# A change to a kernel

A Trainium2 kernel in Tile for eight cores. Each change is traced through the code before it is run; then its result is given, and at the end why.

## The inputs

From the reference program:

~~~python
D_MODEL = 1024
BATCH = 1
SEQ = 256
DEPTH = 2
N_A = DEPTH // 2
N_B = DEPTH - N_A
FOX_HEADS = 16
FOX_HEAD_DIM = D_MODEL // FOX_HEADS
DIFF_HEADS = 8
DIFF_HEAD_DIM = D_MODEL // (2 * DIFF_HEADS)
DIFF_V_DIM = 2 * DIFF_HEAD_DIM
N_EXPERTS = 16
N_GROUPS = 4
EXPERTS_PER_GROUP = N_EXPERTS // N_GROUPS
TOP_K = 2
D_EXPERT = 512
Q_BLOCK = 128
DEEPNORM_ALPHA = (2 * DEPTH) ** 0.25
DEEPNORM_BETA = (8 * DEPTH) ** -0.25
LN_EPS = 1e-5
NEG_INF = -1e30
kernel_name = "yoco_fox_diffattn_grouped_moe_deepnorm_adaln"
~~~

The reference program's inputs, by name, type and shape, before any split over the cores:

~~~text
x: bfloat16 [1, 256, 1024]
c: bfloat16 [1, 1024]
ada_w: bfloat16 [2, 1024, 6144]
ada_b: bfloat16 [2, 6144]
ln_attn_g: bfloat16 [2, 1024]
ln_attn_b: bfloat16 [2, 1024]
ln_ffn_g: bfloat16 [2, 1024]
ln_ffn_b: bfloat16 [2, 1024]
fox_w_in: bfloat16 [1, 1024, 3088]
fox_b_f: bfloat16 [1, 16]
fox_w_o: bfloat16 [1, 1024, 1024]
kv_ada_w: bfloat16 [1024, 2048]
kv_ada_b: bfloat16 [2048]
kv_w: bfloat16 [1024, 2048]
diff_w_q: bfloat16 [1, 1024, 1024]
diff_lambda: bfloat16 [1, 4, 64]
diff_norm_g: bfloat16 [1, 128]
diff_w_o: bfloat16 [1, 1024, 1024]
router_w: bfloat16 [1024, 16]
router_b: bfloat16 [16]
moe_w_gate: bfloat16 [2, 16, 1024, 512]
moe_w_up: bfloat16 [2, 16, 1024, 512]
moe_w_down: bfloat16 [2, 16, 512, 1024]
~~~

## The kernel

This version passes the check below.

~~~python
import math
import ml_dtypes
import numpy as np
import concourse.bass as bass
from concourse import mybir
BF = mybir.dt.bfloat16
F32 = mybir.dt.float32
HF = mybir.dt.float16
ALU = mybir.AluOpType
ACT = mybir.ActivationFunctionType
AX = mybir.AxisListType
GROUPS = [list(range(8))]
EIGHT = ("core_a", "core_b", "hbm")
ALPHA = (2 * 2) ** 0.25
EPS = 1e-5
LAM_INIT = 0.8 - 0.6 * math.exp(-0.3 * 1)
def input_shard_spec():
    return {
        "c": (None, EIGHT),
        "ada_w": (None, EIGHT, None),
        "kv_ada_w": (EIGHT, None),
        "fox_w_o": (None, EIGHT, None),
        "diff_w_q": (None, None, EIGHT),
        "diff_w_o": (None, EIGHT, None),
        "moe_w_gate": (None, EIGHT, None, None),
        "moe_w_up": (None, EIGHT, None, None),
        "moe_w_down": (None, EIGHT, None, None),
    }
def _consts():
    i = np.arange(128)
    ident = np.eye(128, dtype=np.float32)
    tri = (i[:, None] <= i[None, :]).astype(np.float32)
    neg = np.where(i[None, :] <= i[:, None], 0.0, -1e30).astype(np.float32)
    selp = (i[:, None] % 16 == np.arange(16)[None, :]).astype(np.float32)
    sel = np.zeros((128, 196), np.float32)
    sel[i, 67 + 4 * (i % 16)] = 1.0
    ones = np.ones((128, 128), np.float32)
    cb = np.concatenate([ident, tri, ones, neg, selp], axis=1)
    blk = (i[:, None] // 4 == i[None, :] // 4).astype(np.float32) / 1024.0
    cf = np.concatenate([blk, ident], axis=1).astype(np.float32)
    slopes = 2.0 ** (-8.0 * np.arange(1, 9) / 8)
    kb = (slopes[:, None] * np.arange(256)[None, :]).astype(np.float32)
    bf = ml_dtypes.bfloat16
    return cb.astype(bf), sel.astype(bf), cf, kb.astype(bf)
def kernel(tc, ins, outs):
    nc = tc.nc
    consts = [nc.inline_tensor(a, name=n) for a, n in zip(_consts(), ("cst_b", "cst_s", "cst_f", "cst_k"))]
    pid = nc.sync.partition_id()
    E = mybir.EngineType
    with (
        tc.sbuf_pool(name="sb", bufs=1) as P,
        tc.sbuf_pool(name="wk", bufs=2) as W,
        tc.sbuf_pool(name="b4", bufs=3) as B4,
        tc.psum_pool(name="ps", bufs=4) as PS,
        tc.psum_pool(name="pa", bufs=4) as PA,
        tc.manual_schedule(engines={E.PE, E.Activation, E.DVE, E.SP}),
    ):
        _body(tc, nc, ins, outs[0], consts, pid, P, W, B4, PS, PA)
def _body(tc, nc, ins, out, consts, pid, P, W, B4, PS, PA):
    cb_d, cs_d, cf_d, kb_d = consts
    def sb(name, shape, dt=F32, tag=None):
        return P.tile(shape, dt, name=name, tag=tag or name)
    def b4(name, shape, dt=BF):
        return B4.tile(shape, dt, name=name, tag="b4")
    def wk(tag, shape, dt=F32):
        return W.tile(shape, dt, name=tag, tag=tag)
    def ps(shape, dt=F32):
        return PS.tile(shape, dt, name="ps", tag="ps")
    def pa(shape, dt=F32):
        return PA.tile(shape, dt, name="pa", tag="pa")
    mm = nc.tensor.matmul
    V, S, G = nc.vector, nc.scalar, nc.gpsimd
    loads = []
    gate = [None]
    def after(i, j, why):
        tc.add_manual_dep(i.ins, j.ins.name, mybir.DependencyInfo(mybir.DependencyClass.Sync, mybir.DependencyReason.DATA), reason=why)
    def ld(out, in_, depth=None):
        i = nc.sync.dma_start(out=out, in_=in_)
        if gate[0] is not None:
            after(i, gate[0], "load after milestone")
            gate[0] = None
        elif depth and len(loads) >= depth:
            after(i, loads[-depth], "bounded load queue")
        loads.append(i)
        return i
    def lds(pieces, n, depth=None, milestone=None):
        if milestone is not None:
            gate[0] = milestone
        for o, i in pieces[:n]:
            ld(o, i, depth)
        del pieces[:n]
    def allgather(dst, src, name):
        with tc.collective(replica_groups=GROUPS, shared_outs=[dst], sems=1, stream=name) as cc:
            (r,) = cc.sems
            inc = cc.remote_dma_broadcast_einops(dst, src, remote_sem=r, repeat="R p f -> S p R f")
            cc.wait_inc(r, inc, acquire=[dst])
    def alltoall(dst, src, name, pat, **sizes):
        with tc.collective(replica_groups=GROUPS, shared_outs=[dst], sems=1, stream=name) as cc:
            (r,) = cc.sems
            inc = cc.remote_dma_broadcast_einops(dst, src, remote_sem=r, rearrange=pat, sizes=sizes)
            cc.wait_inc(r, inc, acquire=[dst])
    def bc(col):
        return col.unsqueeze(2).to_broadcast([128, 8, 32])
    S.preload_act_table_set("natural_log_exp_and_others")
    cb = sb("cb", [128, 528], BF)
    c_col = sb("c_col", [128, 1], BF)
    ada0a = b4("ada0a", [128, 2048])
    prm = sb("prm", [128, 128], BF)
    prm2 = sb("prm2", [128, 128], BF)
    xs = b4("xs", [128, 2, 1024])
    wrm = sb("wrm", [128, 512], HF)
    V.memset(wrm[:], 0.0)
    V.memset(prm2[64:128, :], 0.0)
    with nc.allow_non_contiguous_dma(reason="128 elements"):
        ld(c_col[:], ins["c"][:, :].rearrange("o p -> p o"))
    ld(ada0a[:], ins["ada_w"][0, :, 0:2048])
    ld(cb[:], cb_d[:, :])
    ld(xs[:], ins["x"][0].rearrange("(t p) d -> p t d", p=128))
    ld(prm[0:96, :], ins["ada_b"][:, :].rearrange("l (k p) -> (l k) p", p=128))
    ld(prm[96:112, :], ins["kv_ada_b"][:].rearrange("(k p) -> k p", p=128))
    fw = ins["fox_w_in"][0].rearrange("(k p) n -> p k n", p=128)
    wf = sb("wf", [128, 8, 2], BF)
    with nc.allow_non_contiguous_dma(reason="two columns"):
        ld(wf[:], fw[:, :, bass.ds(pid * 2 + 3072, 2)])
    ident, tri, tri_ones = cb[:, 0:128], cb[:, 128:256], cb[:, 128:384]
    ones, neg, selp = cb[:, 256:384], cb[:, 384:512], cb[:, 512:528]
    ones_k = sb("ones_k", [128, 128], HF)
    V.memset(ones_k[:], 1.0 / 1024)
    epsc = sb("epsc", [128, 1])
    G.memset(epsc[:], EPS)
    def warm(n, pool=None):
        w = (pool or ps)([128, 512])
        for _ in range(n):
            mm(w[:], lhsT=wrm[:, 0:128], rhs=wrm[:], start=True, stop=True)
    def rsqrt(v, scale=1.0):
        S.activation(v, v, ACT.Ln, bias=epsc[:], scale=scale)
        S.activation(v, v, ACT.Exp, scale=-0.5)
    ce = sb("ce", [128, 1])
    S.activation(ce[:], c_col[:], ACT.Exp, scale=-1.0)
    V.tensor_scalar_add(ce[:], ce[:], 1.0)
    V.reciprocal(ce[:], ce[:])
    cs = sb("cs", [128, 1])
    V.tensor_mul(cs[:], ce[:], c_col[:])
    c2 = sb("c2", [128, 2], HF)
    V.tensor_copy(c2[:, 0:1], cs[:])
    V.tensor_sub(c2[:, 1:2], cs[:], c2[:, 0:1])
    def ada_send(pieces, name):
        n = sum(p.shape[1] // 128 for p in pieces)
        pt = ps([128, n, 2])
        j = 0
        for piece in pieces:
            for q in range(piece.shape[1] // 128):
                mm(pt[:, j, :], lhsT=piece[:, q * 128:q * 128 + 128], rhs=c2[:], start=True, stop=True)
                j += 1
        mine = sb(name + "_m", [128, n])
        mi = V.tensor_reduce(mine[:], pt[:], axis=AX.X, op=ALU.add)
        ev = sb(name + "_e", [128, 8, n])
        allgather(ev[:], mine[:], name)
        return ev, mi
    modc = sb("modc", [128, 112])
    def ada_recv(ev, base):
        n = ev.shape[2]
        dst = modc[:, base:base + n]
        V.tensor_reduce(dst, ev[:].rearrange("p r j -> p j r"), axis=AX.X, op=ALU.add)
        V.tensor_add(dst, dst, adab[:, base:base + n])
    warm(9)
    evA, mA = ada_send([ada0a[:]], "adaA")
    warm(3)
    adab = sb("adab", [128, 112])
    lnc = sb("lnc", [128, 65])
    lna = sb("lna", [128, 64])
    gn = sb("gn", [128, 1])
    ident16 = sb("ident16", [128, 128], HF)
    V.tensor_copy(ident16[:], ident)
    def prep_ada_b():
        pp = ps([128, 128], BF)
        nc.tensor.transpose(pp[:, 0:112], prm[0:112, :], ident[0:112, 0:112])
        V.tensor_copy(adab[:], pp[:, 0:112])
        a4 = adab[:, 0:96].rearrange("p (a k) -> p a k", k=24)[:, :, 8:24]
        V.tensor_scalar_add(a4, a4, 1.0)
        V.tensor_scalar_add(adab[:, 104:112], adab[:, 104:112], 1.0)
    def prep_ln():
        pp = ps([128, 128], BF)
        nc.tensor.transpose(pp[:], prm2[:], ident)
        V.tensor_copy(lnc[:], pp[:, 0:65])
        V.tensor_scalar_mul(lna[:], lnc[:, 0:64], ALPHA)
        V.tensor_scalar_mul(gn[:], lnc[:, 64:65], 1.0 - LAM_INIT)
    def mcol(l, s):
        return modc[:, l * 48 + s * 8:l * 48 + s * 8 + 8]
    def lncol(i, l):
        return lnc[:, i * 16 + l * 8:i * 16 + l * 8 + 8]
    def acol(i, l):
        return lna[:, i * 16 + l * 8:i * 16 + l * 8 + 8]
    wv = sb("wv", [128, 8, 128], BF)
    wq = sb("wq", [128, 8, 128], BF)
    wk_ = sb("wk_", [128, 8, 128], BF)
    bfx = sb("bfx", [128, 2], BF)
    ada0b = sb("ada0b", [128, 4096], BF, "w8a")
    wo = [sb("wo0", [128, 1024], BF), sb("wo1", [128, 1024], BF)]
    xo = sb("xo", [32, 1024], BF)
    rw = sb("rw", [128, 8, 16], BF)
    rb = sb("rb", [32, 16], BF)
    lmb = sb("lmb", [128, 4, 64], BF)
    cf = sb("cf", [128, 256])
    csel = sb("csel", [128, 196], BF)
    gate[0] = mA
    ld(bfx[:], ins["fox_b_f"][0:1, bass.ds(pid * 2, 2)].to_broadcast([128, 2]))
    ld(wq[:], fw[:, :, bass.ds(pid * 128, 128)])
    ld(wk_[:], fw[:, :, bass.ds(pid * 128 + 1024, 128)])
    ld(wv[:], fw[:, :, bass.ds(pid * 128 + 2048, 128)])
    for i, n in enumerate(["ln_attn_g", "ln_attn_b", "ln_ffn_g", "ln_ffn_b"]):
        ld(prm2[16 * i:16 * i + 16, :], ins[n][:, :].rearrange("l (k p) -> (l k) p", p=128))
    ld(prm2[64:65, :], ins["diff_norm_g"][:, :])
    ld(wo[0][:], ins["fox_w_o"][0])
    ld(ada0b[:, 0:2048], ins["ada_w"][0, :, 2048:4096])
    for t in range(2):
        ld(xo[16 * t:16 * t + 16, :], ins["x"][0, bass.ds(pid * 16 + 128 * t, 16), :])
    ld(ada0b[:, 2048:4096], ins["ada_w"][0, :, 4096:6144])
    ld(lmb[:], ins["diff_lambda"][0:1].to_broadcast([128, 4, 64]))
    ld(rw[:], ins["router_w"].rearrange("(k p) e -> p k e", p=128))
    ld(rb[:], ins["router_b"][:].unsqueeze(0).to_broadcast([32, 16]))
    mg, mu, md = {}, {}, {}
    def moe_pieces(l, e):
        t = "w8a w8b w8c".split() if l and e else [None] * 3
        a = sb(f"mg{l}{e}", [128, 8, 512], BF, t[0])
        b = sb(f"mu{l}{e}", [128, 8, 512], BF, t[1])
        d = sb(f"md{l}{e}", [128, 4, 1024], BF, t[2])
        mg[l, e], mu[l, e], md[l, e] = a, b, d
        ga = ins["moe_w_gate"][l, e].rearrange("(k p) f -> p k f", p=128)
        ub = ins["moe_w_up"][l, e].rearrange("(k p) f -> p k f", p=128)
        dd = ins["moe_w_down"][l, e].rearrange("(k p) f -> p k f", p=128)
        r = []
        for h in range(2):
            for w, src in ((a, ga), (b, ub)):
                r.append((w[:, :, 256 * h:256 * h + 256], src[:, :, 256 * h:256 * h + 256]))
        for h in range(2):
            r.append((d[:, 2 * h:2 * h + 2, :], dd[:, 2 * h:2 * h + 2, :]))
        return r
    m00 = moe_pieces(0, 0)
    lds(m00, 1)
    hT = b4("hT", [128, 8, 256], HF)
    KORD = [0, 4, 1, 5, 2, 3, 6, 7]
    xpa = pa([128, 4, 256], BF)
    xpb = pa([128, 4, 256], BF)
    xpc = pa([128, 4, 256], BF)
    xsl = {k: (xpa if k < 4 else xpc if k == 7 else xpb)[:, k % 4, :] for k in range(8)}
    prep_ada_b()
    for k in KORD:
        for t in range(2):
            nc.tensor.transpose(xsl[k][:, t * 128:t * 128 + 128], xs[:, t, k * 128:k * 128 + 128], ident)
    ada_recv(evA, 0)
    warm(4)
    sc0, sh0 = mcol(0, 1), mcol(0, 0)
    for k in KORD:
        if k in (4, 5, 6):
            S.activation(hT[:, k, :], xsl[k], ACT.Identity, bias=sh0[:, k:k + 1], scale=sc0[:, k:k + 1])
        else:
            V.tensor_scalar(hT[:, k, :], xsl[k], sc0[:, k:k + 1], sh0[:, k:k + 1], ALU.mult, ALU.add)
    pf = ps([128, 2, 2])
    for t in range(2):
        for i, k in enumerate(KORD):
            mm(pf[:, t, :], lhsT=hT[:, k, t * 128:t * 128 + 128], rhs=wf[:, k, :], start=(i == 0), stop=(i == 7))
    fz = sb("fz", [128, 2, 2])
    V.tensor_tensor(fz[:], pf[:], bfx[:].unsqueeze(1).to_broadcast([128, 2, 2]), op=ALU.add)
    fa = sb("fa", [128, 2, 2])
    V.scalar_tensor_tensor(fa[:], fz[:], -1.0, fz[:], op0=ALU.mult, op1=ALU.max)
    S.activation(fa[:], fa[:], ACT.Exp, scale=-1.0)
    S.activation(fa[:], fa[:], ACT.Ln, bias=1.0)
    V.tensor_scalar_min(fz[:], fz[:], 0.0)
    nlh = sb("nlh", [128, 2, 2, 2], HF)
    nlf = sb("nlf", [128, 2, 2])
    V.tensor_sub(nlh[:, 0], fa[:], fz[:])
    V.tensor_sub(nlf[:], fa[:], fz[:])
    V.tensor_sub(nlh[:, 1], nlf[:], nlh[:, 0])
    qT = sb("qT", [128, 256], HF)
    kT = sb("kT", [128, 256], HF)
    pq = ps([128, 256])
    for i, k in enumerate(KORD):
        mm(pq[:], lhsT=wq[:, k, :], rhs=hT[:, k, :], start=(i == 0), stop=(i == 7))
    S.mul(qT[:], pq[:], 0.125)
    pk = ps([128, 256])
    for i, k in enumerate(KORD):
        mm(pk[:], lhsT=wk_[:, k, :], rhs=hT[:, k, :], start=(i == 0), stop=(i == 7))
    LG = {}
    def fox_bias(t, h):
        pl = LG[t, h] = (pa if t else ps)([128, 256])
        n = 128 * (t + 1)
        for j in range(2):
            if t:
                mm(pl[:, 0:256], lhsT=nlh[:, j, 0, h:h + 1].to_broadcast([128, 128]), rhs=tri_ones, start=(j == 0), stop=False)
            mm(pl[:, t * 128:n], lhsT=nlh[:, j, t, h:h + 1].to_broadcast([128, 128]), rhs=tri, start=(j == 0 and t == 0), stop=False)
        mm(pl[:, t * 128:n], lhsT=ident, rhs=neg, start=False, stop=False)
    def qk(t, h, q, k):
        n = 128 * (t + 1)
        mm(LG[t, h][:, 0:n], lhsT=q[64 * h:64 * h + 64, t * 128:t * 128 + 128], rhs=k[64 * h:64 * h + 64, 0:n], start=False, stop=True)
    V.tensor_copy(kT[:, 0:128], pk[:, 0:128])
    S.copy(kT[:, 128:256], pk[:, 128:256])
    pvt_ = []
    def vmm(t):
        p = pa([128, 128])
        pvt_.append(p)
        for i, k in enumerate(KORD):
            mm(p[:], lhsT=hT[:, k, t * 128:t * 128 + 128], rhs=wv[:, k, :], start=(i == 0), stop=(i == 7))
    NM, PE_, SS = {}, {}, {}
    def smax(t, h):
        n = 128 * (t + 1)
        NM[t, h] = nm = wk(f"nm{t}{h}", [128, 1])
        V.tensor_reduce(nm[:], LG[t, h][:, 0:n], axis=AX.X, op=ALU.max, negate=True)
    def sexp(t, h):
        n = 128 * (t + 1)
        PE_[t, h] = pe = wk(f"pe{t}{h}", [128, 256], HF)
        SS[t, h] = ss = wk(f"ss{t}{h}", [128, 1])
        S.activation(pe[:, 0:n], LG[t, h][:, 0:n], ACT.Exp, bias=NM[t, h][:], accum_out=ss[:])
    def snorm(t, h):
        n = 128 * (t + 1)
        V.reciprocal(SS[t, h][:], SS[t, h][:])
        V.tensor_scalar_mul(PE_[t, h][:, 0:n], PE_[t, h][:, 0:n], SS[t, h][:])
    PT = {}
    def ptrans(t, cps):
        n = t + 1
        pts = []
        for h in range(2):
            if t or not h:
                pt = ps([128, 2, 128], HF)
            for kt in range(n):
                nc.tensor.transpose(pt[:, kt if t else h, :], PE_[t, h][:, kt * 128:kt * 128 + 128], ident16[:])
            pts.append(pt)
        if t:
            for h in range(2):
                PT[t, h] = wk(f"PT{t}{h}", [128, n, 128], HF)
                cps[h](PT[t, h][:], pts[h][:])
        else:
            d = wk("PT0", [128, 2, 1, 128], HF)
            cps[0](d[:, :, 0, :], pts[0][:])
            for h in range(2):
                PT[t, h] = d[:, h]
    oT = [sb("oT0", [128, 256], HF), sb("oT1", [128, 256], HF)]
    part = {}
    def pvmm(t):
        po = pa([128, 128])
        for h in range(2):
            for kt in range(t + 1):
                mm(po[64 * h:64 * h + 64, :], lhsT=v0[:, kt, 64 * h:64 * h + 64], rhs=PT[t, h][:, kt, :], start=(kt == 0), stop=(kt == t))
        return po
    def oproj(l, t, rowscale=None):
        dst = sb(f"op{l}{t}", [128, 1024], HF, f"opp{t}")
        ci = None
        for h in range(2):
            pp = ps([128, 512])
            mm(pp[:], lhsT=oT[l][:, t * 128:t * 128 + 128], rhs=wo[l][:, h * 512:h * 512 + 512], start=True, stop=True)
            d = dst[:, h * 512:h * 512 + 512]
            if rowscale is None:
                ci = (S.copy if h else V.tensor_copy)(d, pp[:])
            else:
                ci = (S.mul if h else V.tensor_scalar_mul)(d, pp[:], rowscale[:])
        return dst, ci
    def exchange(dst_name, src, t):
        rv = sb(dst_name, [128, 1024], HF, f"rv{t}")
        alltoall(rv[:], src[:], dst_name, "R (S p) f -> S (R p) f", S=8)
        return rv
    v0 = sb("v0", [128, 2, 128], HF)
    for h in range(2):
        fox_bias(0, h)
    for h in range(2):
        qk(0, h, qT, kT)
    vmm(0)
    for h in range(2):
        smax(0, h)
        sexp(0, h)
    S.copy(v0[:, 0, :], pvt_[0][:])
    snorm(0, 0)
    snorm(0, 1)
    for h in range(2):
        fox_bias(1, h)
        qk(1, h, qT, kT)
    smax(1, 0)
    sexp(1, 0)
    ptrans(0, [V.tensor_copy])
    vmm(1)
    smax(1, 1)
    sexp(1, 1)
    po0 = pvmm(0)
    S.copy(v0[:, 1, :], pvt_[1][:])
    V.tensor_copy(oT[0][:, 0:128], po0[:])
    snorm(1, 0)
    snorm(1, 1)
    def ada_b(lo, hi, name):
        pB = pa([128, hi - lo, 2])
        for j in range(lo, hi):
            mm(pB[:, j - lo, :], lhsT=ada0b[:, j * 128:j * 128 + 128], rhs=c2[:], start=True, stop=True)
        mine = sb(name + "_m", [128, hi - lo])
        V.tensor_reduce(mine[:], pB[:], axis=AX.X, op=ALU.add)
        ev = sb(name + "_e", [128, 8, hi - lo])
        allgather(ev[:], mine[:], name)
        return ev
    op0 = sb("op00", [128, 1024], HF, "opp0")
    pps = [ps([128, 512]), ps([128, 512])]
    for h in range(2):
        mm(pps[h][:], lhsT=oT[0][:, 0:128], rhs=wo[0][:, h * 512:h * 512 + 512], start=True, stop=True)
    S.copy(op0[:, 0:512], pps[0][:])
    ptrans(1, [V.tensor_copy, S.copy])
    V.tensor_copy(op0[:, 512:1024], pps[1][:])
    rvs = [exchange("opr00", op0, 0)]
    po1 = pvmm(1)
    S.copy(oT[0][:, 128:256], po1[:])
    evB = [ada_b(0, 16, "adaB")]
    op1, ci = oproj(0, 1)
    rvs.append(exchange("opr01", op1, 1))
    evB.append(ada_b(16, 32, "adaB2"))
    prep_ln()
    xop = pa([128, 8, 32], BF)
    for k in range(8):
        nc.tensor.transpose(xop[:, k, :], xo[:, k * 128:k * 128 + 128], ident[0:32, 0:32])
    xa0 = sb("xa0", [128, 8, 32])
    S.mul(xa0[:], xop[:], ALPHA)
    lp = sb("lp", [128, 2, 64])
    le = sb("le", [128, 2])
    nlam = sb("nlam", [128, 1])
    def lam_sums():
        V.tensor_tensor(lp[:], lmb[:, 0:4:2, :], lmb[:, 1:4:2, :], op=ALU.mult)
        V.tensor_reduce(le[:], lp[:], axis=AX.X, op=ALU.add)
    ada_recv(evB[0], 16)
    AF, BFc = {}, {}
    def prep_layer(l, e=V):
        AF[l] = sb(f"af_{l}", [128, 8])
        e.tensor_tensor(AF[l][:], lncol(0, l), mcol(l, 4), op=ALU.mult)
        BFc[l] = sb(f"bf_{l}", [128, 8])
        e.tensor_tensor(BFc[l][:], lncol(1, l), mcol(l, 4), op=ALU.mult)
        e.tensor_tensor(BFc[l][:], BFc[l][:], mcol(l, 3), op=ALU.add)
    def reduce_T(rvs):
        py = pa([128, 8, 32])
        for t in range(2):
            for k in range(8):
                mi = mm(py[:, k, t * 16:t * 16 + 16], lhsT=rvs[t][:, k * 128:k * 128 + 128], rhs=selp, start=True, stop=True)
        return py, mi
    def norm_T(py, gcol, xa, name, gap=None, gap2=None):
        z = sb(name + "z", [128, 8, 32], F32, "z_T")
        z2 = sb(name + "z2", [128, 8, 32], BF, "z2_T")
        z1 = sb(name + "z1", [128, 8, 32], HF, "z1_T")
        hv = (slice(0, 4), slice(4, 8))
        for h in hv:
            V.tensor_tensor(z[:, h], py[:, h], gcol[:, h].unsqueeze(2).to_broadcast([128, 4, 32]), op=ALU.mult)
        for h in hv:
            V.tensor_tensor(z[:, h], z[:, h], xa[:, h], op=ALU.add)
            S.activation(z2[:, h], z[:, h], ACT.Square)
        for h in hv:
            V.tensor_copy(z1[:, h], z[:, h])
        if gap is not None:
            gap()
        s1, s2 = ps([128, 32]), ps([128, 32])
        for st, s in ((s1, z1), (s2, z2)):
            for k in range(8):
                mm(st[:], lhsT=ones_k[:], rhs=s[:, k, :], start=(k == 0), stop=(k == 7))
        vr = wk("vr_T", [128, 32])
        mn = wk("mn_T", [128, 32])
        V.tensor_copy(mn[:], s1[:])
        S.activation(vr[:], s1[:], ACT.Square)
        if gap2 is not None:
            gap2()
        mb = mn[:].unsqueeze(1)
        G.tensor_tensor(z[:, 6:8], z[:, 6:8], mb.to_broadcast([128, 2, 32]), op=ALU.subtract)
        V.tensor_tensor(vr[:], s2[:], vr[:], op=ALU.subtract)
        V.tensor_tensor(z[:, 0:6], z[:, 0:6], mb.to_broadcast([128, 6, 32]), op=ALU.subtract)
        rsqrt(vr[:])
        return z, vr
    def affine16(c, rs, a, b, name, split=False):
        ac = sb(name + "ac", [128, 8, 32], F32, "affac")
        r = [sb(f"{name}{i}", [128, 4, 32], HF, f"aff16{i}") for i in range(2)]
        ev = []
        def col(v, h):
            return v[:, h].unsqueeze(2).to_broadcast([128, h.stop - h.start, 32])
        def row(h):
            return rs[:].unsqueeze(1).to_broadcast([128, h.stop - h.start, 32])
        lo, mid, hi = slice(0, 4), slice(4, 6), slice(6, 8)
        for e, h in ((G, hi), (V, lo), (V, mid)):
            e.tensor_tensor(ac[:, h], c[:, h], col(a, h), op=ALU.mult)
        for e, h in ((G, hi), (V, lo), (V, mid)):
            e.tensor_tensor(ac[:, h], ac[:, h], row(h), op=ALU.mult)
        V.tensor_tensor(r[0][:], ac[:, lo], col(b, lo), op=ALU.add)
        ev.append(gather(r[0], name + "g0"))
        G.tensor_tensor(r[1][:, 2:4], ac[:, hi], col(b, hi), op=ALU.add)
        vi = V.tensor_tensor(r[1][:, 0:2], ac[:, mid], col(b, mid), op=ALU.add)
        ev.append(gather(r[1], name + "g1"))
        low = None
        if split:
            low = [sb(f"{name}l{i}", [128, 4, 32], HF, f"aff16l{i}") for i in range(2)]
            for i, h in enumerate((lo, slice(4, 8))):
                V.tensor_tensor(ac[:, h], ac[:, h], col(b, h), op=ALU.add)
            for i, h in enumerate((lo, slice(4, 8))):
                vi = V.tensor_tensor(low[i][:], ac[:, h], r[i][:], op=ALU.subtract)
        return ev, (r, low), vi
    def residual(c, rs, a, b, dst, behind):
        i = G.tensor_tensor(c[:], c[:], rs[:].unsqueeze(1).to_broadcast([128, 8, 32]), op=ALU.mult)
        after(i, behind, "off the critical path")
        G.tensor_tensor(c[:], c[:], bc(a), op=ALU.mult)
        G.tensor_tensor(dst, c[:], bc(b), op=ALU.add)
    def gather(src, name):
        ev = sb(name, [128, 8, 4, 32], HF, ("x2g" if name.startswith("x2") else "hg") + name[-1])
        allgather(ev[:].rearrange("p r k t -> p r (k t)"), src[:].rearrange("p k t -> p (k t)"), name)
        return ev
    def tokv(a, k):
        return a[k // 4][:, :, k % 4, :].rearrange("p r (t q) -> p t r q", t=2)
    def router(hf, l):
        pl = ps([32, 16])
        for j, part in enumerate(hf):
            for k in range(8):
                mm(pl[:], lhsT=part[k // 4][:, k % 4, :], rhs=rw[:, k, :], start=(j == 0 and k == 0), stop=(j == 1 and k == 7))
        nm = wk("rnm", [32, 1])
        V.tensor_reduce(nm[:], pl[:], axis=AX.X, op=ALU.max, negate=True)
        ex = wk("rex", [32, 16])
        ssum = wk("rss", [32, 1])
        S.activation(ex[:], pl[:], ACT.Exp, bias=nm[:], accum_out=ssum[:])
        S.preload_act_table_set("silu_and_others")
        V.reciprocal(ssum[:], ssum[:])
        sel = wk("rsel", [32, 4, 2, 2])
        V.scalar_tensor_tensor(sel[:].rearrange("p a b c -> p (a b c)"), ex[:], ssum[:], rb[:], op0=ALU.mult, op1=ALU.add)
        M = wk("rM", [32, 4, 2])
        N = wk("rN", [32, 4, 2])
        V.tensor_tensor(M[:], sel[:, :, :, 0], sel[:, :, :, 1], op=ALU.max)
        V.tensor_tensor(N[:], sel[:, :, :, 0], sel[:, :, :, 1], op=ALU.min)
        t1 = wk("rt1", [32, 4])
        t2 = wk("rt2", [32, 4])
        n1 = wk("rn1", [32, 4])
        V.tensor_tensor(t1[:], M[:, :, 0], M[:, :, 1], op=ALU.max)
        V.tensor_tensor(t2[:], M[:, :, 0], M[:, :, 1], op=ALU.min)
        V.tensor_tensor(n1[:], N[:, :, 0], N[:, :, 1], op=ALU.max)
        V.tensor_tensor(t2[:], t2[:], n1[:], op=ALU.max)
        V.tensor_tensor(t1[:], t1[:], t2[:], op=ALU.add)
        gm = wk("rgm", [32, 1])
        V.tensor_reduce(gm[:], t1[:], axis=AX.X, op=ALU.max)
        V.tensor_scalar(t1[:], t1[:], gm[:], None, ALU.is_ge)
        mk = wk("rmk", [32, 4, 4])
        selg = sel[:].rearrange("p a b c -> p a (b c)")
        V.tensor_tensor(mk[:], selg, t2[:].unsqueeze(2).to_broadcast([32, 4, 4]), op=ALU.is_ge)
        V.tensor_tensor(mk[:], mk[:], t1[:].unsqueeze(2).to_broadcast([32, 4, 4]), op=ALU.mult)
        w = wk("rw_", [32, 16])
        ws = wk("rws", [32, 1])
        V.scalar_tensor_tensor(w[:], ex[:], 1.0, mk[:].rearrange("p a b -> p (a b)"), op0=ALU.mult, op1=ALU.mult, accum_out=ws[:])
        V.reciprocal(ws[:], ws[:])
        gt = sb(f"gt{l}", [32, 8, 2])
        gi = V.tensor_scalar_mul(gt[:].rearrange("p s e -> p (s e)"), w[:], ws[:])
        gm_ = sb(f"gm{l}", [32, 8, 2])
        alltoall(gm_[:], gt[:], f"gt{l}", "R p S e -> S p R e")
        return gm_, gi
    def gate_rows(gm_, l):
        gd = sb(f"gd{l}", [32, 2, 2, 8, 32], HF, "gd")
        gh = wk("gh", [32, 2, 2, 8], HF)
        gv = gm_[:].rearrange("p r e -> p e r")
        V.tensor_copy(gh[:, 0], gv)
        V.tensor_tensor(gh[:, 1], gv, gh[:, 0], op=ALU.subtract)
        idb = ident[0:32, 0:32].unsqueeze(1).to_broadcast([32, 16, 32])
        for j in range(2):
            V.tensor_tensor(
                gd[:, j].rearrange("p e r t -> p (e r) t"),
                gh[:, j].rearrange("p e r -> p (e r)").unsqueeze(2).to_broadcast([32, 16, 32]), idb, op=ALU.mult)
        return gd
    def gate_rows2(gd, l):
        pg = ps([128, 512])
        for j in range(2):
            mm(pg[:], lhsT=ones[0:32, :], rhs=gd[:, j].rearrange("p e r t -> p (e r t)"), start=(j == 0), stop=(j == 1))
        grow = sb(f"grow{l}", [128, 2, 256], F32, "grow")
        for e in range(2):
            S.copy(grow[:, e].rearrange("p (t r q) -> p r t q", t=2, r=8), pg[:, e * 256:e * 256 + 256].rearrange("p (r t q) -> p r t q", t=2, r=8))
        return grow
    def moe(hall, gm_, l, hooks):
        acc = {}
        grow = [None]
        first = [None]
        aT = {}
        held = []
        def scale(e, m, u, eng=None):
            aT[e, m] = a = wk(f"aT{m}", [128, 256], HF)
            (eng or G).tensor_tensor(a[:], u[:], grow[0][:, e, :], op=ALU.mult)
        def gu_mm(out, w_, m, ks):
            for k in ks:
                mi = mm(out, lhsT=w_[:, k, m * 128:m * 128 + 128], rhs=tokv(hall, k), start=(k == 0), stop=(k == 7))
                if first[0] is None:
                    first[0] = mi
        def act_up(e, m, pg, pu):
            s = wk("sil", [128, 256])
            S.activation(s[:], pg, ACT.Silu)
            u = wk(f"uT{m}", [128, 256], HF)
            V.tensor_tensor(u[:], s[:], pu, op=ALU.mult)
            if grow[0] is None:
                held.append((e, m, u))
            else:
                scale(e, m, u, V if m == 3 else G)
        def gate_up(e, m):
            pgu = ps([128, 2, 256])
            for j, w_ in enumerate((mg[l, e], mu[l, e])):
                gu_mm(pgu[:, j, :], w_, m, range(8))
            act_up(e, m, pgu[:, 0, :], pgu[:, 1, :])
        def gate_up_pair():
            pp = [(m, w_, ps([128, 256])) for m in range(2) for w_ in (mg[l, 0], mu[l, 0])]
            for ks in (range(4), range(4, 8)):
                for m, w_, p in pp:
                    gu_mm(p[:], w_, m, ks)
            for m in range(2):
                act_up(0, m, pp[2 * m][2][:], pp[2 * m + 1][2][:])
        def down(e, t, ms):
            for h in range(2):
                if (t, h) not in acc:
                    acc[t, h] = pa([128, 512])
                for m in ms:
                    mm(acc[t, h][:], lhsT=aT[e, m][:, t * 128:t * 128 + 128], rhs=md[l, e][:, m, h * 512:h * 512 + 512],
                       start=(e == 0 and m == 0), stop=(e == 1 and m == 3))
        gate_up_pair()
        hooks["start"](first[0])
        gate_up(0, 2)
        gd = gate_rows(gm_, l)
        gate_up(0, 3)
        grow[0] = gate_rows2(gd, l)
        for i, x in enumerate(held):
            scale(*x, V if i % 2 else G)
        hooks["mid"]()
        gate_up(1, 0)
        gate_up(1, 1)
        down(0, 0, range(4))
        down(0, 1, range(4))
        hooks["m1"]()
        gate_up(1, 2)
        gate_up(1, 3)
        S.preload_act_table_set("natural_log_exp_and_others")
        hooks["late"]()
        down(1, 0, range(3))
        down(1, 1, [0])
        r = []
        for t in range(2):
            down(1, t, range(1 if t else 3, 4))
            mp = sb(f"mp{l}{t}", [128, 1024], HF, f"opp{t}")
            V.tensor_copy(mp[:, 0:512], acc[t, 0][:])
            ci = S.copy(mp[:, 512:1024], acc[t, 1][:])
            r.append(exchange(f"mpr{l}{t}", mp, t))
        return r, ci
    ada1a = sb("ada1a", [128, 4096], BF, "w8b")
    ada1b = sb("ada1b", [128, 4096], BF, "w8c")
    dq = sb("dq", [128, 8, 128], BF, "wq")
    dk = sb("dk", [128, 8, 128], BF, "wk_")
    dv = sb("dv", [128, 8, 128], BF, "wv")
    kbias = sb("kbias", [128, 256], BF)
    kvw = ins["kv_w"].rearrange("(k p) n -> p k n", p=128)
    lds(m00, 3, None, ci)
    py, _ = reduce_T(rvs)
    def gap0():
        ada_recv(evB[1], 32)
        prep_layer(0, G)
    z, rs = norm_T(py, mcol(0, 2), xa0, "an0", gap0)
    warm(7)
    hall, hf, hi = affine16(z, rs, AF[0], BFc[0], "hh0", True)
    m01 = moe_pieces(0, 1)
    lds(m00, 2, None, hi)
    lam_sums()
    S.activation(le[:], le[:], ACT.Exp)
    gm_, gi = router(hf, 0)
    V.tensor_sub(nlam[:], le[:, 1:2], le[:, 0:1])
    V.tensor_scalar_add(nlam[:], nlam[:], -LAM_INIT)
    warm(1)
    x1 = sb("x1_0", [128, 8, 32], F32, "x1T")
    m10 = moe_pieces(1, 0)
    identn = sb("identn", [128, 128], HF)
    def start0(mi):
        i = G.tensor_scalar(identn[:], ident16[:], nlam[:], None, ALU.mult)
        after(i, mi, "off the critical path")
        residual(z, rs, acol(0, 0), acol(1, 0), x1[:], mi)
        D = 3
        lds(m01, 6, D, gi)
        ld(ada1a[:, 0:2048], ins["ada_w"][1, :, 0:2048], D)
        ld(ada1b[:, 2048:4096], ins["kv_ada_w"][:, :], D)
        ld(ada1a[:, 2048:4096], ins["ada_w"][1, :, 2048:4096], D)
        ld(ada1b[:, 0:2048], ins["ada_w"][1, :, 4096:6144], D)
        ld(dq[:], ins["diff_w_q"][0].rearrange("(k p) n -> p k n", p=128), D)
        ld(dk[:], kvw[:, :, bass.ds(pid * 128, 128)], D)
        ld(dv[:], kvw[:, :, bass.ds(pid * 128 + 1024, 128)], D)
        ld(kbias[:], kb_d[bass.ds(pid, 1), :].to_broadcast([128, 256]), D)
        ld(wo[1][:], ins["diff_w_o"][0], D)
        ld(cf[:], cf_d[:, :], D)
        ld(csel[:], cs_d[:, :], D)
    sh2 = sb("sh2", [128, 2, 8], HF)
    dqs = sb("dqs", [128, 8, 128], HF)
    dks = sb("dks", [128, 8, 128], HF)
    dvs = sb("dvs", [128, 8, 128], HF)
    nothing = lambda: None
    rvs, ci = moe(hall, gm_, 0, {"start": start0, "mid": nothing, "m1": nothing, "late": nothing})
    evc, mC = ada_send([ada1a[:], ada1b[:]], "adaC")
    lds(m10, 2, None, mC)
    s_q, s_kv = mcol(1, 1), modc[:, 104:112]
    py, _ = reduce_T(rvs)
    shv = modc[:, 16:112].rearrange("p (a k) -> p a k", k=48)[:, :, 32:40]
    bqk = sb("bqk", [128, 3])
    blk, identf = cf[:, 0:128], cf[:, 128:256]
    def ada_part(j):
        V.tensor_reduce(modc[:, 48 + j:64 + j], evc[:, :, j:j + 16].rearrange("p r j -> p j r"), axis=AX.X, op=ALU.add)
    def gap1():
        ada_part(0)
        ada_part(48)
    def gap2():
        for j in (48, 96):
            V.tensor_add(modc[:, j:j + 16], modc[:, j:j + 16], adab[:, j:j + 16])
    def bias_qkv():
        pb = pa([128, 3])
        for i, w_ in enumerate((dq, dk, dv)):
            for k in range(8):
                mm(pb[:, i:i + 1], lhsT=w_[:, k, :], rhs=sh2[:, min(i, 1), k:k + 1], start=(k == 0), stop=(k == 7))
        return pb
    z, rs = norm_T(py, mcol(0, 5), x1, "fn0", gap1, gap2)
    S.copy(sh2[:], shv)
    warm(3)
    x2all, _, hi = affine16(z, rs, lncol(2, 0), lncol(3, 0), "x2T")
    m11 = moe_pieces(1, 1)
    for k in range(8):
        hi = V.tensor_scalar_mul(dqs[:, k, :], dq[:, k, :], s_q[:, k:k + 1])
        if k == 1:
            lds(m10, 4, None, hi)
            lds(m11, 1)
        S.mul(dks[:, k, :], dk[:, k, :], s_kv[:, k:k + 1])
    xa2 = sb("xa2", [128, 8, 32], F32, "xa0")
    for t in range(2):
        for h in range(2):
            LG[t, h] = pl = ps([128, 256])
            n = 128 * (t + 1)
            mm(pl[:, 0:n], lhsT=ident, rhs=kbias[:, 0:n], start=True, stop=False)
            mm(pl[:, t * 128:n], lhsT=ident, rhs=neg, start=False, stop=False)
    warm(1, pa)
    pb = bias_qkv()
    V.tensor_copy(bqk[:], pb[:])
    V.tensor_scalar_mul(bqk[:, 0:1], bqk[:, 0:1], 0.125)
    for k in range(8):
        (S.mul if k in (5, 7) else V.tensor_scalar_mul)(dvs[:, k, :], dv[:, k, :], s_kv[:, k:k + 1])
    QT = [sb(f"q1{t}", [128, 128], HF) for t in range(2)]
    KT = [sb(f"k1{t}", [128, 128], HF) for t in range(2)]
    VT = [sb(f"v1{t}", [128, 128], HF) for t in range(2)]
    def x2tok(t, k):
        return tokv(x2all, k)[:, t]
    def pmm(p, w_, t, ks):
        for k in ks:
            mi = mm(p[:], lhsT=w_[:, k, :], rhs=x2tok(t, k), start=(k == 0), stop=(k == 7))
        return mi
    QK_ = [(pa([128, 128]), w_, t) for t in range(2) for w_ in (dqs, dks)]
    for p, w_, t in QK_:
        mi = pmm(p, w_, t, range(4))
    def qproj(t):
        p = QK_[2 * t][0]
        pmm(*QK_[2 * t], range(4, 8))
        S.activation(QT[t][:], p[:], ACT.Identity, bias=bqk[:, 0:1], scale=0.125)
    def kproj(t):
        p = QK_[2 * t + 1][0]
        pmm(*QK_[2 * t + 1], range(4, 8))
        V.tensor_scalar_add(KT[t][:], p[:], bqk[:, 1:2])
    def vproj(t):
        p = pa([128, 128])
        pmm(p, dvs, t, range(8))
        vT = wk("vT", [128, 128], HF)
        S.activation(vT[:], p[:], ACT.Identity, bias=bqk[:, 2:3])
        return vT
    def vtrans(t, vT, cp):
        pt = pa([128, 128], HF)
        nc.tensor.transpose(pt[:], vT[:], ident16[:])
        cp(VT[t][:], pt[:])
    def qk1(t, h):
        for j in range(t + 1):
            mm(LG[t, h][:, j * 128:j * 128 + 128], lhsT=QT[t][64 * h:64 * h + 64, :], rhs=KT[j][64 * h:64 * h + 64, :], start=False, stop=(j == t))
    qproj(0)
    h4, h2 = sb("adC4", [128, 4, 32]), sb("adC2", [128, 2, 32])
    after(G.tensor_tensor(h4[:], evc[:, 0:4, 16:48], evc[:, 4:8, 16:48], op=ALU.add), mi, "off the critical path")
    G.tensor_tensor(h2[:], h4[:, 0:2], h4[:, 2:4], op=ALU.add)
    G.tensor_tensor(h2[:, 0], h2[:, 0], h2[:, 1], op=ALU.add)
    G.tensor_tensor(modc[:, 64:96], h2[:, 0], adab[:, 64:96], op=ALU.add)
    prep_layer(1, G)
    residual(z, rs, acol(2, 0), acol(3, 0), xa2[:], mi)
    rows = {}
    def expand(name, col, exact=False):
        n = 1 if exact else 2
        hl = wk("rc_hl", [128, 2, 8], HF)
        after(G.tensor_copy(hl[:, 0, :], col), mi, "off the critical path")
        if not exact:
            G.tensor_tensor(hl[:, 1, :], col, hl[:, 0, :], op=ALU.subtract)
        ex = sb("rc_ex" + name, [128, n, 2, 32, 4], HF)
        for j in range(n):
            G.tensor_copy(ex[:, j], hl[:, j, :].rearrange("p (g c) -> p c g", c=2).unsqueeze(2).to_broadcast([128, 2, 32, 4]))
        return ex, n
    exs = {n: expand(n, col, x) for n, col, x in (("FG", lncol(2, 1), True), ("FB", lncol(3, 1), True), ("GF", mcol(1, 5), False))}
    kproj(0)
    qproj(1)
    qk1(0, 0)
    qk1(0, 1)
    for h in range(2):
        smax(0, h)
        sexp(0, h)
    kproj(1)
    vT0 = vproj(0)
    qk1(1, 0)
    qk1(1, 1)
    DG = {}
    def sdiag(t, h):
        DG[t, h] = d = wk(f"dg{t}{h}", [128, 128], HF)
        V.reciprocal(SS[t, h][:], SS[t, h][:])
        if h:
            V.tensor_scalar_mul(d[:], identn[:], SS[t, h][:])
        else:
            V.tensor_scalar_mul(d[:], ident16[:], SS[t, h][:])
    def dtrans(t):
        PT[t] = []
        pps = []
        for kt in range(t + 1):
            pp = ps([128, 128])
            for h in range(2):
                mm(pp[:], lhsT=PE_[t, h][:, kt * 128:kt * 128 + 128], rhs=DG[t, h][:], start=(h == 0), stop=(h == 1))
            pps.append(pp)
        PP[t] = pps
    def dcopy(t):
        for kt, cp in zip(range(t + 1), (V.tensor_copy, S.copy)):
            d = wk(f"PT1{t}{kt}", [128, 128], HF)
            cp(d[:], PP[t][kt][:])
            PT[t].append(d)
    PO, PP = {}, {}
    def dpv(t):
        PO[t] = po, pod = pa([128, 128]), pa([128, 128])
        for kt in range(t + 1):
            mm(po[:], lhsT=VT[kt][:], rhs=PT[t][kt][:], start=(kt == 0), stop=(kt == t))
        for kt in range(t + 1):
            mm(pod[:], lhsT=PT[t][kt][:], rhs=VT[kt][:], start=(kt == 0), stop=(kt == t))
    def dnorm(t):
        sq = wk("sq", [128, 128])
        ms = sb(f"ms{t}", [128, 1])
        S.activation(sq[:], PO[t][1][:], ACT.Square, accum_out=ms[:])
        rsqrt(ms[:], 1.0 / 128)
        return ms
    def dgain(t):
        V.tensor_scalar_mul(oT[1][:, t * 128:t * 128 + 128], PO[t][0][:], gn[:])
    sdiag(0, 0)
    smax(1, 0)
    sexp(1, 0)
    sdiag(0, 1)
    smax(1, 1)
    sexp(1, 1)
    vtrans(0, vT0, V.tensor_copy)
    vT1 = vproj(1)
    dtrans(0)
    dcopy(0)
    dpv(0)
    sdiag(1, 0)
    vtrans(1, vT1, S.copy)
    sdiag(1, 1)
    dtrans(1)
    dgain(0)
    dcopy(1)
    ms = [dnorm(0)]
    ops = []
    def dproj(t):
        op = sb(f"op1{t}", [128, 1024], HF, f"opp{t}")
        pps = [ps([128, 512]), ps([128, 512])]
        for h in range(2):
            mm(pps[h][:], lhsT=oT[1][:, t * 128:t * 128 + 128], rhs=wo[1][:, h * 512:h * 512 + 512], start=True, stop=True)
        ops.append((op, pps))
    dproj(0)
    dpv(1)
    dgain(1)
    ms.append(dnorm(1))
    dproj(1)
    rvs = []
    for t in range(2):
        op, pps = ops[t]
        V.tensor_scalar_mul(op[:, 0:512], pps[0][:], ms[t][:])
        ci = S.mul(op[:, 512:1024], pps[1][:], ms[t][:])
        rvs.append(exchange(f"opr1{t}", op, t))
    lds(m11, 2, None, ci)
    for name, (ex, n) in exs.items():
        pr = ps([128, 256])
        for c in range(2):
            for j in range(n):
                mm(pr[:, c * 128:c * 128 + 128], lhsT=ex[:, j, c].rearrange("p t g -> p (t g)"), rhs=ident, start=(j == 0), stop=(j == n - 1))
        rows[name] = r = sb("row" + name, [128, 256])
        S.copy(r[:], pr[:])
    py, _ = reduce_T(rvs)
    z, rs = norm_T(py, mcol(1, 2), xa2, "an1")
    warm(7)
    hall, hf, hi = affine16(z, rs, AF[1], BFc[1], "hh1", True)
    lds(m11, 3, None, hi)
    gm_, gi = router(hf, 1)
    warm(1)
    x1c = sb("x1c", [128, 2, 32, 4])
    def start1(mi):
        i = G.tensor_tensor(z[:], z[:], rs[:].unsqueeze(1).to_broadcast([128, 8, 32]), op=ALU.mult)
        after(i, mi, "off the critical path")
        G.tensor_tensor(z[:], z[:], bc(acol(0, 1)), op=ALU.mult)
        G.tensor_tensor(x1c[:].rearrange("p c t g -> p g c t"), z[:].rearrange("p (g c) t -> p g c t", c=2),
                        acol(1, 1).rearrange("p (g c) -> p g c", c=2).unsqueeze(3).to_broadcast([128, 4, 2, 32]), op=ALU.add)
    x1P = sb("x1P", [128, 256])
    def mid1():
        pr = ps([128, 256])
        for c in range(2):
            nc.tensor.transpose(pr[:, c * 128:c * 128 + 128], x1c[:, c].rearrange("p t g -> p (t g)"), identf)
        V.tensor_copy(x1P[:], pr[:])
    rvs, _ = moe(hall, gm_, 1, {"start": start1, "mid": nothing, "m1": mid1, "late": nothing})
    warm(1)
    py = ps([128, 256])
    i = 0
    for t in range(2):
        if t:
            warm(3)
        for g in range(4):
            w0 = 67 - 64 * t - g
            mm(py[:], lhsT=csel[:, w0:w0 + 128], rhs=rvs[t][:, g * 256:g * 256 + 256], start=(i == 0), stop=(i == 7))
            i += 1
    z = sb("zf", [128, 256])
    zj = sb("zj", [128, 256])
    st = sb("stf", [128, 4])
    hv = (slice(0, 128), slice(128, 256))
    for h in hv:
        V.tensor_mul(z[:, h], py[:, h], rows["GF"][:, h])
    for j, h in enumerate(hv):
        V.scalar_tensor_tensor(z[:, h], z[:, h], 1.0, x1P[:, h], op0=ALU.mult, op1=ALU.add, accum_out=st[:, j:j + 1])
    S.activation(zj[:, hv[0]], z[:, hv[0]], ACT.Square, accum_out=st[:, 2:3])
    V.scalar_tensor_tensor(zj[:, hv[1]], z[:, hv[1]], 1.0, z[:, hv[1]], op0=ALU.mult, op1=ALU.mult, accum_out=st[:, 3:4])
    psm, psq = ps([128, 1]), ps([128, 1])
    for p, o in ((psm, 0), (psq, 2)):
        for j in range(2):
            mm(p[:], lhsT=blk, rhs=st[:, o + j:o + j + 1], start=(j == 0), stop=(j == 1))
    mn = sb("mnf", [128, 1])
    V.tensor_copy(mn[:], psm[:])
    em = sb("emf", [128, 1])
    V.scalar_tensor_tensor(em[:], mn[:], mn[:, 0:1], epsc[:], op0=ALU.mult, op1=ALU.subtract)
    V.tensor_scalar(em[:], em[:], -1.0, None, ALU.mult)
    m2 = sb("m2f", [128, 1])
    S.activation(m2[:], psq[:], ACT.Ln, bias=em[:])
    S.activation(m2[:], m2[:], ACT.Exp, scale=-0.5)
    V.scalar_tensor_tensor(z[:], z[:], mn[:, 0:1], rows["FG"][:], op0=ALU.subtract, op1=ALU.mult)
    fob = sb("fob", [128, 256], BF)
    V.scalar_tensor_tensor(fob[:], z[:], m2[:], rows["FB"][:], op0=ALU.mult, op1=ALU.add)
    fall = b4("fall", [128, 8, 256])
    ov = out[0].rearrange("(t r p) (g f) -> t p g r f", t=2, r=8, g=4)
    for i in range(4):
        allgather(fall[32 * i:32 * i + 32], fob[32 * i:32 * i + 32, :], f"fin{i}")
    for i in range(4):
        p = 8 * (i % 2)
        (nc.sync, nc.scalar)[i % 2].dma_start(out=ov[i // 2, p:p + 8].rearrange("p g r f -> (p g) r f"), in_=fall[32 * i:32 * i + 32])
~~~

## The check

Each version is built for the chip and then run in the instruction-level simulator with its race detector on. The run must end, and the outputs must be finite and agree with the reference within bounds. A version can fail by a data race, a semaphore race, a deadlock, NaN or inf, wrong values, a read of memory that it has not written, or a refusal by the build. The simulator fills memory that was never written with NaN and refuses most reads of bytes that still belong to an earlier tile. Tile gives a tile its slot at its first write; tiles of one tag take their slots in the order in which the code first writes them, while other ready work may be reordered; a deadlock over slots is found when the kernel is built.

## Change 1, to the kernel above

~~~diff
--- before.py
+++ after.py
@@ -912,12 +912,12 @@
         V.scalar_tensor_tensor(z[:, h], z[:, h], 1.0, x1P[:, h], op0=ALU.mult, op1=ALU.add, accum_out=st[:, j:j + 1])
     S.activation(zj[:, hv[0]], z[:, hv[0]], ACT.Square, accum_out=st[:, 2:3])
     V.scalar_tensor_tensor(zj[:, hv[1]], z[:, hv[1]], 1.0, z[:, hv[1]], op0=ALU.mult, op1=ALU.mult, accum_out=st[:, 3:4])
-    psm, psq = ps([128, 1]), ps([128, 1])
-    for p, o in ((psm, 0), (psq, 2)):
-        for j in range(2):
-            mm(p[:], lhsT=blk, rhs=st[:, o + j:o + j + 1], start=(j == 0), stop=(j == 1))
+    psm, psq = ps([128, 2]), ps([128, 1])
+    mm(psm[:], lhsT=blk, rhs=st[:, 0:2], start=True, stop=True)
+    for j in range(2):
+        mm(psq[:], lhsT=blk, rhs=st[:, 2 + j:3 + j], start=(j == 0), stop=(j == 1))
     mn = sb("mnf", [128, 1])
-    V.tensor_copy(mn[:], psm[:])
+    V.tensor_reduce(mn[:], psm[:], axis=AX.X, op=ALU.add)
     em = sb("emf", [128, 1])
     V.scalar_tensor_tensor(em[:], mn[:], mn[:, 0:1], epsc[:], op0=ALU.mult, op1=ALU.subtract)
     V.tensor_scalar(em[:], em[:], -1.0, None, ALU.mult)
@@ -926,7 +926,8 @@
     S.activation(m2[:], m2[:], ACT.Exp, scale=-0.5)
     V.scalar_tensor_tensor(z[:], z[:], mn[:, 0:1], rows["FG"][:], op0=ALU.subtract, op1=ALU.mult)
     fob = sb("fob", [128, 256], BF)
-    V.scalar_tensor_tensor(fob[:], z[:], m2[:], rows["FB"][:], op0=ALU.mult, op1=ALU.add)
+    G.scalar_tensor_tensor(fob[:, 192:256], z[:, 192:256], m2[:], rows["FB"][:, 192:256], op0=ALU.mult, op1=ALU.add)
+    V.scalar_tensor_tensor(fob[:, 0:192], z[:, 0:192], m2[:], rows["FB"][:, 0:192], op0=ALU.mult, op1=ALU.add)
     fall = b4("fall", [128, 8, 256])
     ov = out[0].rearrange("(t r p) (g f) -> t p g r f", t=2, r=8, g=4)
     for i in range(4):
~~~

### Trace

1. The diff, hunk by hunk.
 - Hunk 1a: `psm` grows from [128, 1] to [128, 2] fp32. It stays in tag "ps" with 4 slots, as does `psq`.
 - Hunk 1b: the two accumulating matmuls into `psm` become one over `st[:, 0:2]` with `start=True, stop=True`. The `psq` pair is written out with `rhs=st[:, 2 + j:3 + j]`.
 - Hunk 1c: `mn` is now written by `V.tensor_reduce(mn[:], psm[:], axis=AX.X, op=ALU.add)` instead of a copy.
 - Hunk 2: the last `V.scalar_tensor_tensor` into `fob` [128, 256] bf16 is split. GpSimd takes columns 192:256 and VectorE takes 0:192.

2. `psm` slot and bank. A [128, 2] fp32 tile is 8 bytes per partition, and PSUM tiles are padded to one 2 KiB bank, so the slot size is unchanged. Tag "ps" still gets tiles in the order `py`, `psm`, `psq` at the tail, with `warm(3)` taking one between. First-write order is `psm` (its matmul) and then `psq`, as before. Live at once are `psm` and `psq`, two of four slots, since `py` has had its last read before `st[:, 0:2]` is complete, and the warm tile has no reader. Slot pressure is unaltered.

3. Arithmetic of the mean. `blk` is [128, 128] fp32 with 1/1024 inside groups of four partitions. Before, PSUM held blk.T @ st0 + blk.T @ st1. Now column 0 holds blk.T @ st0 and column 1 holds blk.T @ st1. K=128, M=128, N=2: the operand shapes match `psm[:]` [128, 2]. The reduce along X adds the two columns and gives [128, 1], the same sum up to fp32 rounding.

4. Could a clear or a leftover bit harm the new matmul? `start=True` clears the bank's written-bits over the four quadrants and overwrites columns 0 and 1. Nothing accumulates afterwards in that bank, since `psq` lives in another one. Both columns are written before the reduce reads them.

5. Who writes `st[:, 0:2]`? The loop `for j, h in enumerate(hv)` runs twice: j=0 has `accum_out=st[:, 0:1]` and j=1 has `accum_out=st[:, 1:2]`. Both are VectorE instructions before the matmul, and Tile derives its waits from the tile accesses. For `psq`, j=0 reads `st[:, 2:3]`, written by the ScalarE Square, and j=1 reads `st[:, 3:4]`, written by VectorE. The old index was `o + j:o + j + 1` with o=2, which gives 2:3 and 3:4: identical. Flags are start at j=0 and stop at j=1.

6. Legality of the reduce. One PSUM fp32 input, one SBUF fp32 output, axis X. `ada_send` already reduces `pt[:]` from PSUM with ALU.add to an fp32 tile. The output is fp32, so the low-precision accumulation check has no cause. The engines meet on bank `psm` only as PE write and then DVE read, a tracked dependency. The first read of `mn` is `em`, after the reduce in program order and through a tracked tile.

7. Operands of the GpSimd instruction. Output `fob[:, 192:256]` is an SBUF tile; input `z[:, 192:256]` is the SBUF tile "zf"; the pointer scalar `m2[:]` is an SBUF tile [128, 1] fp32; `rows["FB"][:, 192:256]` is `sb("rowFB", [128, 256])`, SBUF fp32. None is in PSUM, so the Trainium skill's ban on GpSimd with PSUM (its PSUM page) is not touched. All widths are 64. The output casts fp32 to bf16; the kernel's GpSimd already writes HF from fp32 in `affine16`.

8. Does GpSimd accept `scalar_tensor_tensor`? The printed kernel issues `G.tensor_tensor`, `G.tensor_copy` and `G.tensor_scalar(identn[:], ident16[:], nlam[:], None, ALU.mult)`, the last with a [128, 1] pointer scalar. The fused two-op form on G appears nowhere else. The Trainium skill does not say which elementwise instructions GpSimd lacks. The compound op is mult then add, both ordinary ALU ops. No printed line shows a refusal, so this remains an open risk rather than a finding.

9. Are the bytes written before the GpSimd read? `z` is written whole by the preceding V instruction with "FG", `m2` by the second ScalarE activation, and `rowFB` by `S.copy(r[:], pr[:])` long before. "rowFB" is a tag of its own in a bufs=1 pool, with no later tile in it. Pool is not in `manual_schedule(engines={E.PE, E.Activation, E.DVE, E.SP})`, so the scheduler places the instruction itself, yet its cross-engine dependencies are still tracked and waited for.

10. Could the two writers of `fob` collide? GpSimd writes bytes 384 to 511 of each row and VectorE bytes 0 to 383. These are disjoint, and both only read `z`, `m2` and `rowFB`. The shared SBUF port pair can make one engine block, which costs time only. Each Q7 core works on its own 16 partitions, and no earlier Pool instruction wrote any of these inputs.

11. Does every gather wait for both writers? `allgather(fall[32 * i:32 * i + 32], fob[32 * i:32 * i + 32, :], f"fin{i}")` for i=0 reads partitions 0 to 31, columns 0 to 255; for i=3, partitions 96 to 127. Each region overlaps both writes, so both are RAW predecessors. `affine16` has the same shape: G fills `r[1][:, 2:4]`, V fills `r[1][:, 0:2]`, and `gather(r[1], ...)` reads the whole. Should the sends be issued from Pool, the wait falls behind a G instruction that depends on nothing the collective produces, so no cycle arises.

12. Slots and semaphores. `fob` and `fall` keep their tags and sizes. No collective is added or removed, and each still opens `sems=1` with its own stream. First-write order in "b4" is unchanged.

13. Forecast. The mean keeps its value, the PSUM slot order holds, and the split output covers 0:192 and 192:256 with no gap. The riskiest new access is the GpSimd write of `fob[:, 192:256]` read by four broadcasts; the tracked read of `fob[32 * i:32 * i + 32, :]` orders it. The remaining doubt is whether the builder takes the fused op on GpSimd. A pass is the likelier outcome.

Verdict before the run: it passes the check (chance of passing: 77 in 100).

### Result

The version was refused by the build.

~~~text
ValueError: I-1888: Engine Pool is invalid for TensorScalarPtr instruction. Must be DVE. A scalar_tensor_tensor runs only on the Vector engine (DVE), and the compiler refuses the program. Use nc.vector.scalar_tensor_tensor
~~~

## Trying a fix

The message I-1888 refuses a `scalar_tensor_tensor` on Pool, which the builder lowers to TensorScalarPtr and permits only on DVE. Change 1 set it off with `G.scalar_tensor_tensor(fob[:, 192:256], ...)`, the only such call on `G`; every other printed one is on `V`. Step 8 left this form as an open risk without finding it. The operands and widths are not at issue. A repair has to let GpSimd form `z * m2 + rowFB` on columns 192:256 from instructions it accepts. The kernel issues `G.tensor_scalar(identn[:], ident16[:], nlam[:], None, ALU.mult)` and `G.tensor_tensor(..., op=ALU.add)`. Those two forms give the product and the sum. Moving the slice back to `V` would undo the split. The product can stay in `z[:, 192:256]`, which nothing else reads afterwards.

~~~diff
--- before.py
+++ after.py
@@ -927,5 +927,6 @@
     V.scalar_tensor_tensor(z[:], z[:], mn[:, 0:1], rows["FG"][:], op0=ALU.subtract, op1=ALU.mult)
     fob = sb("fob", [128, 256], BF)
-    G.scalar_tensor_tensor(fob[:, 192:256], z[:, 192:256], m2[:], rows["FB"][:, 192:256], op0=ALU.mult, op1=ALU.add)
+    G.tensor_scalar(z[:, 192:256], z[:, 192:256], m2[:], None, ALU.mult)
+    G.tensor_tensor(fob[:, 192:256], z[:, 192:256], rows["FB"][:, 192:256], op=ALU.add)
     V.scalar_tensor_tensor(fob[:, 0:192], z[:, 0:192], m2[:], rows["FB"][:, 0:192], op0=ALU.mult, op1=ALU.add)
     fall = b4("fall", [128, 8, 256])
~~~

Both Pool forms are already built elsewhere in the kernel, so the refusal should go. The new write to `z[:, 192:256]` is in place with equal patterns, and the VectorE instruction reads only `z[:, 0:192]`. Each Q7 core keeps to its own partitions, and the product stays fp32 before the bf16 sum. No tile, slot or collective is added. The remaining risk is a fault in the reduced `psm` that the refusal hid, which looks small. Chance of passing: 91 in 100.

The patched version passed the check.

The run confirms that the builder takes both Pool forms, and that the outputs stay in bounds with the reduced `psm` in the same version; it was not run on a chip. The patch cures the fault. The split at column 192 and the `psm` hunk both stand. It gives up only the fused form: Pool issues two instructions and writes the product back into `z[:, 192:256]`. The code shows no other place to mend.

## Why change 1 failed

The engine alone decides: a `scalar_tensor_tensor` runs only on the Vector engine. The rule comes from the build's message. In the kernel before the change every such call is issued through `V`, the one into `fob` included, and that protected it. The other half of the split, on `V` over columns 0:192, is legal.

On a chip. The build refuses this version, so no program exists and nothing reaches a chip.

The trace in hindsight. Step 8 went wrong. It saw that "The fused two-op form on G appears nowhere else" and closed with "No printed line shows a refusal, so this remains an open risk rather than a finding". It weighed the ALU ops, "both ordinary", and the separate forms that `G` does get; neither shows that the engine takes the fused form.

The printed code leaned the other way. Pool gets `tensor_tensor`, `tensor_copy`, `tensor_scalar` and `memset`, while each `scalar_tensor_tensor` goes to `V`: in the router, for `fa`, for `em`, and in the tail. That pattern is evidence, not proof; the refusal itself is stated only by the message. Step 7 checked memories, dtypes and widths of the operands but not the pair of instruction and engine. Step 13 named the GpSimd write of `fob[:, 192:256]` as the riskiest access for its ordering, kept the engine question as "The remaining doubt", and still called a pass the likelier outcome.

The deciding readings of `psm`, `st` and the disjoint columns of `fob` in steps 2 to 6 and 10 hold.

To carry over. When a change moves an instruction to GpSimd, check that very instruction form against the engine, not only its operands' memory and dtype; `scalar_tensor_tensor` is accepted on the Vector engine only.
